# A change to a kernel

A Trainium2 kernel in Tile. Each change is traced through the code before it is run; then its result is given, and at the end why.

## The inputs

From the reference program:

~~~python
D_MODEL = 1024
BATCH = 1
SEQ = 2048
DEPTH = 1
EXPAND = 2
D_MIX = EXPAND * D_MODEL
GROUP_W = D_MIX // 2
RET_HEADS = 8
RET_HEAD_DIM = GROUP_W // RET_HEADS
CHUNK = 128
ROPE_THETA = 10000.0
POOL_WINDOWS = (2, 4, 8, 16)
N_POOL = len(POOL_WINDOWS)
POOL_C = GROUP_W // N_POOL
N_PROJ = 6
EPS = 1e-6
kernel_name = "hybrid_retention_pool_parallel_heads"
_drawn_inputs = setup_inputs
def setup_inputs(seed: int = 0) -> dict:
    key = jax.random.key(seed)
    ks = jax.random.split(key, 10)
    x = jax.random.normal(ks[0], (BATCH, SEQ, D_MODEL), jnp.float32)
    offs = jax.random.randint(ks[1], (BATCH, 1), 0, 1024, dtype=jnp.int32)
    positions = (offs + jnp.arange(SEQ, dtype=jnp.int32)[None, :]).astype(jnp.int32)
    w_in = jax.random.normal(ks[2], (DEPTH, D_MODEL, N_PROJ * GROUP_W), jnp.float32) * D_MODEL ** -0.5
    w_out = jax.random.normal(ks[3], (DEPTH, D_MIX, D_MODEL), jnp.float32) * D_MIX ** -0.5
    pool_w = jax.random.normal(ks[4], (DEPTH, N_POOL, POOL_C, POOL_C), jnp.float32) * POOL_C ** -0.5
    pool_scale = 1.0 + 0.1 * jax.random.normal(ks[5], (DEPTH, GROUP_W), jnp.float32)
    ret_norm_g = 1.0 + 0.02 * jax.random.normal(ks[6], (DEPTH, GROUP_W), jnp.float32)
    pre_norm_g = 1.0 + 0.02 * jax.random.normal(ks[7], (DEPTH, D_MODEL), jnp.float32)
    post_norm_g = 1.0 + 0.02 * jax.random.normal(ks[8], (DEPTH, D_MODEL), jnp.float32)
    return {"x": x, "positions": positions, "w_in": w_in, "w_out": w_out,
            "pool_w": pool_w, "pool_scale": pool_scale, "ret_norm_g": ret_norm_g,
            "pre_norm_g": pre_norm_g, "post_norm_g": post_norm_g}
def setup_inputs(seed=0):
    import zlib
    import numpy as np
    out = dict(_drawn_inputs(seed))
    spreads = {}
    factors = {}
    for name, (base, spread) in spreads.items():
        noise = np.random.default_rng([zlib.crc32(name.encode()), seed]).standard_normal(out[name].shape)
        drawn = base * np.exp(spread * noise) if base else spread * noise
        out[name] = __import__('jax').numpy.asarray(drawn.astype(out[name].dtype))
    for name, factor in factors.items():
        out[name] = (out[name] * factor).astype(out[name].dtype)
    return out
~~~

## The kernel

This version passes the check below. Parts that the changes do not touch are left out, as marked.

~~~python
import math
from contextlib import ExitStack
import numpy as np
import concourse.bass as bass
import concourse.tile as tile
from concourse import mybir
from concourse._compat import with_exitstack
F32 = mybir.dt.float32
F32R = mybir.dt.float32r
I32 = mybir.dt.int32
AF = mybir.ActivationFunctionType
ALU = mybir.AluOpType
P = 128
SEQ = 2048
DM = 1024
KT = DM // P
KH = KT // 2
BLK = 512
NBLK = SEQ // BLK
CPB = BLK // P
HEADS = 8
HD = 128
FT = 16
# ... lines 24 to 26 left out
HIST = 16
MAGIC = 12582912.0
RSQRT_SEED = 1597463007.0
PI_SAFE = 3.1415925
GAMMAS = [1.0 - 2.0 ** (-5.0 - h) for h in range(HEADS)]
C_ID, C_TRI, C_G2, C_EPS, C_CNT, C_INVF, C_SGN, C_HPI = 0, 128, 256, 264, 272, 336, 337, 338
C_W = 339
def _two_pi_parts():
    rest = 2.0 * math.pi
    parts = []
    for _ in range(3):
        m, e = math.frexp(rest)
        part = math.ldexp(math.floor(m * 256.0), e - 8)
        parts.append(part)
        rest -= part
    parts.append(float(np.float32(rest)))
    return parts
def _constants():
# ... lines 45 to 53 left out
    half = HD // 2
    expo = -(np.arange(half, dtype=np.float32) / np.float32(half))
    c[:, C_INVF] = np.tile(10000.0 ** expo.astype(np.float64), 2)
    c[:, C_SGN] = np.where(idx < half, -1.0, 1.0)
    c[:, C_HPI] = math.pi / 2.0
# ... lines 59 to 62 left out
def layer_kernel(ctx: ExitStack, tc: tile.TileContext, x, xt, pos, wt, wut, wo, pw, cols, postg, const, out):
    nc = tc.nc
    kp = ctx.enter_context(tc.tile_pool(name="kp", bufs=1))
    res = ctx.enter_context(tc.tile_pool(name="res", bufs=1))
    wp = ctx.enter_context(tc.tile_pool(name="wp", bufs=1))
    tmp = ctx.enter_context(tc.tile_pool(name="tmp", bufs=1))
    sml = ctx.enter_context(tc.tile_pool(name="sml", bufs=3))
    ps = ctx.enter_context(tc.tile_pool(name="ps", bufs=1, space=bass.MemoryType.PSUM))
    dr = ctx.enter_context(tc.tile_pool(name="dr", bufs=1, space=bass.MemoryType.DRAM))
    warm = kp.tile([P, 1], F32, name="warm")
    nc.vector.memset(warm, 0.0)
    nc.scalar.activation(out=warm, in_=warm, func=AF.Silu)
    cst = kp.tile([P, C_W], F32, name="cst")
    col = kp.tile([P, 3 * KT], F32, name="col")
    ones = kp.tile([P, P], F32, name="ones")
# ... lines 78 to 84 stand in the diff
    tabd = {b: dr.tile([P, 2, BLK], F32, name=f"tabd{b}", tag=f"tabd{b}") for b in (2, 3)}
    state = [kp.tile([P, HD], F32, name=f"state{h}", tag=f"state{h}") for h in range(HEADS)]
    hist = [kp.tile([P, HIST], F32, name=f"hist{f}", tag=f"hist{f}") for f in range(KT)]
    def X(name):
        return wp.tile([P, BLK], F32, name=name, tag="x", bufs=NX)
    def XH(name):
        return wp.tile([P, BLK], F32, name=name, tag="xh", bufs=NXH)
    def T(name):
        return tmp.tile([P, BLK + HIST], F32, name=name, tag="t", bufs=NT)
    def acc(name):
        return ps.tile([P, BLK], F32, name=name, tag="acc", bufs=4)
    def rps(name):
        return ps.tile([P, BLK], F32, name=name, tag="rt", bufs=4)
    def r32(ap):
        return ap.bitcast(F32R)
    def rsqrt(v, n, name):
        y = sml.tile([P, n], F32, name=f"y_{name}", tag=f"rsy{n}")
        t = sml.tile([P, n], F32, name=f"t_{name}", tag=f"rst{n}")
        nc.vector.tensor_scalar(out=y.bitcast(I32), in0=v.bitcast(I32), scalar1=-0.5, scalar2=RSQRT_SEED,
                                op0=ALU.mult, op1=ALU.add)
        for _ in range(3):
            nc.vector.scalar_tensor_tensor(out=t, in0=y, scalar=-0.5, in1=v, op0=ALU.mult, op1=ALU.mult)
            nc.vector.tensor_tensor(out=t, in0=t, in1=y, op=ALU.mult)
            nc.vector.scalar_tensor_tensor(out=y, in0=t, scalar=1.5, in1=y, op0=ALU.add, op1=ALU.mult)
        return y
    def split(hi, lo, val, eng=None):
        nc.scalar.copy(out=r32(hi), in_=val)
        (eng or nc.vector).tensor_tensor(out=r32(lo), in0=val, in1=hi, op=ALU.subtract)
    slots = []
    def slot():
        if slots:
            for stage in slots.pop(0):
                stage()
    def later(i, stage):
        while len(slots) <= i:
            slots.append([])
        slots[i].append(stage)
    class Resident:
        def __init__(self, n):
            self.n, self.raw, self.hi, self.lo = n, {}, {}, {}
        def tile(self, name):
            return res.tile([P, DM], F32, name=f"{name}_{self.n}", tag="rl", bufs=15)
        def pair(self, name):
            return [self.tile(f"{name}_{q}") for q in range(2)]
# ... lines 129 to 158 stand in the diff
                hi = res.tile([P, DM], F32, name=f"rh{p}{q}_{self.n}", tag="rh", bufs=14)
                lo = self.tile(f"rl{p}{q}")
                split(hi, lo, val[q], eng)
                self.hi[p].append(hi)
                self.lo[p].append(lo)
        def fetch(self, p, src):
            val = self.pair(f"m{p}")
            for q in range(2):
                view = src[q]
                dst = val[q] if len(view.shape) == 2 else val[q].rearrange("p (f c) -> p f c", f=2)
                nc.sync.dma_start(out=dst, in_=view)
            self.split(p, val)
    def load_h(r, b0, b1):
        b11 = r.pair("b11")
        b12 = [X(f"b12_{r.n}_{j}") for j in range(KH)]
        for q in range(2):
            nc.sync.dma_start(out=b11[q], in_=xt[b0, q])
            for j in range(2):
                nc.sync.dma_start(out=b12[2 * q + j], in_=xt[b1, q][:, j * BLK:(j + 1) * BLK])
        b22, b21 = r.pair("b22"), r.pair("b21")
        for q in range(2):
            nc.sync.dma_start(out=b22[q], in_=xt[b1, 2 + q])
# ... lines 181 to 199 stand in the diff
        src = {p: made[n, p] for p in range(1, 8) if (n, p) in made}
        if n >= 2:
            f0 = (n - 2) * KT
            src[1] = [o_view(f0, q, 0) for q in range(2)]
            src[2] = [o_view(f0 + KH, q, 0) for q in range(2)]
            src[3] = [o_view(f0 + KH, q, BLK) for q in range(2)]
        return src
    def combine_tile(n, j, b11, b12, b21, b22, keep):
        s = slice((j % 2) * BLK, (j % 2 + 1) * BLK)
        def put(p, t):
            nc.gpsimd.dma_start(out=made[n, p][j // 2][:, s], in_=t)
        def op(p, a, b, alu):
            t = T(f"c{n}{p}{j}")[:, :BLK]
            nc.vector.tensor_tensor(out=t, in0=a, in1=b, op=alu)
            put(p, t)
            return t
        if keep:
            for p, t in ((1, b11), (2, b21), (3, b22)):
                put(p, t)
        t1 = op(5, b11, b12, ALU.subtract)
        t2 = op(6, b22, t1, ALU.add)
# ... lines 221 to 230 left out
        combine_tile(1, j, t["b11"], t["b12"], t["b21"], t["b22"], True)
    def combine_o(n, j):
        f0, t = (n - 2) * KT, {}
        for name, f, c0 in (("b11", f0 + j, 0), ("b12", f0 + j, BLK), ("b22", f0 + KH + j, BLK),
                            ("b21", f0 + KH + j, 0)):
            t[name] = T(f"{name}_{n}{j}")[:, :BLK]
            nc.sync.dma_start(out=t[name], in_=wo[f, :, c0:c0 + BLK])
        combine_tile(n, j, t["b11"], t["b12"], t["b21"], t["b22"], False)
    class Unit:
# ... lines 240 to 243 left out
        def load(self):
            self.raw = {}
            def land(name, q):
                t, view = X(f"{name}_{self.name}"), self.quads[q]
                dst = t if len(view.shape) == 2 else t.rearrange("p (f t) -> p f t", f=KH)
                nc.sync.dma_start(out=dst, in_=view)
                self.raw[name] = t
                return dst
            s1 = land("S1", "21")
            s3 = land("S3", "11")
            nc.gpsimd.dma_start(out=s1, in_=self.quads["22"], accum_op=ALU.add)
            nc.gpsimd.dma_start(out=s3, in_=self.quads["21"], accum_op=ALU.add)
            for q in ("11", "12", "22"):
                land(q, q)
        def add(self, k, a, b, eng):
            t = X(f"s{k}_{self.name}")
            eng.tensor_tensor(out=t, in0=a, in1=b, op=ALU.add)
            self.raw[k] = t
        def split(self, p, k, eng=None):
            hi, lo = XH(f"h{p}_{self.name}"), X(f"l{p}_{self.name}")
            split(hi, lo, self.raw.pop(k), eng)
            self.op[p] = (hi, lo)
        def prep(self, i):
            raw = self.raw
            if i == 0:
                self.add("S2", raw["S1"], raw["11"], nc.vector)
            elif i == 1:
                self.split(1, "11")
            elif i == 2:
                self.add("S4", raw["S2"], raw["12"], nc.vector)
                self.split(6, "S2")
            elif i == 3:
                self.split(2, "12")
            elif i == 4:
                self.split(5, "S1")
            elif i == 5:
                self.split(7, "S3")
            elif i == 7:
                self.split(4, "22")
            elif i == 8:
                self.split(3, "S4")
        def product(self, p, r):
# ... lines 286 to 289 left out
            whi, wlo = self.op.pop(p)
# ... lines 291 to 317 left out
            elif p == 7:
                def c22(dst):
                    nc.vector.tensor_tensor(out=dst, in0=o, in1=self.x5, op=ALU.subtract)
# ... lines 321 to 323 left out
            elif p == 3:
                def c12(dst):
                    nc.vector.tensor_tensor(out=dst, in0=o, in1=self.u2, op=ALU.subtract)
                self.uses["12"](c12, False)
    def landed(c, in_psum, name):
        if in_psum:
            t = T(name)[:, :BLK]
            nc.scalar.copy(out=t, in_=c)
            return t
        t = T(name)[:, :BLK]
        c(t)
        return t
    def stats_rows(b, tiles):
        ss = sml.tile([P, 2 * CPB], F32, name=f"ss{b}", tag="ss", bufs=4)
        for st in range(CPB):
            for j in range(2):
                r = tiles(st, j)
# ... lines 341 to 379 stand in the diff
        nc.vector.tensor_tensor(out=v, in0=s2[:, :, 0], in1=s2[:, :, 1], op=ALU.add)
        return v
    def scale_h(b, ss, n=CPB):
        v = sml.tile([P, n], F32, name=f"ms{b}", tag=f"ms{n}")
        nc.vector.tensor_scalar(out=v, in0=ss, scalar1=1.0 / DM, scalar2=EPS, op0=ALU.mult, op1=ALU.add)
        return rsqrt(v, n, f"h{b}")
    def diagonals(b, rs):
        dg = T(f"dg{b}")
        dg3 = dg[:, :BLK].rearrange("p (s t) -> p s t", s=CPB)
        nc.vector.tensor_tensor(out=dg3, in0=ident.unsqueeze(1).broadcast_to([P, CPB, P]),
                                in1=rs.unsqueeze(2).broadcast_to([P, CPB, P]), op=ALU.mult)
        return dg
    rb = {}
    def spread_h(b, dg, keep):
        o = rps(f"rb{b}")
        nc.tensor.matmul(o, ones, dg[:, :BLK], start=True, stop=True)
        rb[b] = o
        if keep:
            rb[b] = T(f"rb{b}")[:, :BLK]
            nc.vector.tensor_copy(out=rb[b], in_=o)
    tabs = {}
    def table_tiles(b):
        tabs[b] = [tmp.tile([P, BLK], F32, name=f"{n}{b}", tag=n, bufs=2) for n in ("cos", "sin")]
        return tabs[b]
    def tables(b):
# ... lines 405 to 427 stand in the diff
    def rope(c, in_psum, b, name):
        o = T(f"rot_{name}")[:, :BLK]
        if in_psum:
            p = c
        else:
            c(o)
            p = o
        sw = T(f"sw_{name}")[:, :BLK]
        nc.scalar.copy(out=sw[0:64, :], in_=p[64:128, :])
        nc.scalar.copy(out=sw[64:128, :], in_=p[0:64, :])
        nc.vector.tensor_tensor(out=o, in0=p, in1=tabs[b][0], op=ALU.mult)
        nc.gpsimd.tensor_tensor(out=sw, in0=sw, in1=tabs[b][1], op=ALU.mult)
# ... lines 440 to 445 stand in the diff
            self.gam = GAMMAS[h] ** P
        def scores(self):
            n = self.n
            tp = rps(f"kt{n}")
            for c in chunks:
                nc.tensor.transpose(out=tp[:, c], in_=self.k[:, c], identity=ident)
            sp = rps(f"sp{n}")
            for c in chunks:
                nc.tensor.matmul(sp[:, c], self.k[:, c], self.q[:, c], start=True, stop=True)
            self.kn = T(f"kn{n}")[:, :BLK]
            nc.scalar.copy(out=self.kn, in_=tp)
            self.sT = T(f"sT{n}")[:, :BLK]
            nc.vector.scalar_tensor_tensor(out=self.sT.rearrange("p (c t) -> p c t", c=CPB),
                                           in0=sp.rearrange("p (c t) -> p c t", c=CPB),
                                           scalar=1.0 / self.gam, in1=tri4, op0=ALU.mult, op1=ALU.mult)
        def values(self):
            tp = rps(f"vt{self.n}")
            for c in chunks:
                nc.tensor.transpose(out=tp[:, c], in_=self.vT[:, c], identity=ident)
            self.v = T(f"vn{self.n}")[:, :BLK]
# ... lines 466 to 483 left out
        def outputs(self):
            n, b, h = self.n, self.b, self.h
            op = rps(f"op{n}")
            for i, c in enumerate(chunks):
                first = b == 0 and i == 0
# ... lines 489 to 491 left out
            if self.last is not None:
                nc.vector.scalar_tensor_tensor(out=state[h], in0=self.r[CPB - 1], scalar=self.gam, in1=self.last,
                                               op0=ALU.mult, op1=ALU.add)
            bst = sml.tile([P, CPB, 6], F32, name=f"bst{n}", tag="bst")
            mv = sml.tile([P, CPB, 2], F32, name=f"mv{n}", tag="mv")
            for i, c in enumerate(chunks):
                nc.vector.bn_stats(out=bst[:, i, :], in_=op[:, c])
                nc.vector.bn_aggr(out=mv[:, i, :], in_=bst[:, i, :])
            var = sml.tile([P, CPB], F32, name=f"var{n}", tag="var")
            nc.vector.tensor_scalar(out=var, in0=mv[:, :, 1], scalar1=cst[:, C_EPS + h:C_EPS + h + 1],
                                    scalar2=None, op0=ALU.add)
            rs = rsqrt(var, CPB, f"o{n}")
            self.on = T(f"on{n}")[:, :BLK]
            shift = sml.tile([P, CPB], F32, name=f"sh{n}", tag="sh")
            nc.vector.scalar_tensor_tensor(out=shift, in0=mv[:, :, 0], scalar=-1.0, in1=rs,
                                           op0=ALU.mult, op1=ALU.mult)
            for i, c in enumerate(chunks):
                nc.scalar.activation(out=self.on[:, c], in_=op[:, c], func=AF.Identity, scale=rs[:, i:i + 1],
                                     bias=shift[:, i:i + 1])
        def gated(self):
            tp = rps(f"ot{self.n}")
            for c in chunks:
# ... lines 514 to 520 stand in the diff
    def head_units(h, b0, b1):
        p0, p1 = Head(h, b0), Head(h, b1)
        def q0(c, i):
            p0.q = rope(c, i, b0, f"q{p0.n}")
        def q1(c, i):
            p1.q = rope(c, i, b1, f"q{p1.n}")
        def k0(c, i):
            p0.k = rope(c, i, b0, f"k{p0.n}")
        def k1(c, i):
            p1.k = rope(c, i, b1, f"k{p1.n}")
        def q1_last(c, i):
            q1(c, i)
            later(1, p0.scores)
            later(3, p1.scores)
        def silu(p, c, i):
            p.sg = T(f"sg{p.n}")[:, :BLK]
            if not i:
                c(p.sg)
                c = p.sg
            nc.scalar.activation(out=p.sg, in_=c, func=AF.Silu)
# ... lines 541 to 559 left out
    def pool_unit(f, b0, b1):
        g = f // 2
        win, E = WINDOWS[g], BLK + HIST
        sg, ub = {}, {}
        def gate(b):
            def use(c, i):
                t = T(f"gp{f}_{b}")[:, :BLK]
                if not i:
                    c(t)
                    c = t
                nc.scalar.activation(out=t, in_=c, func=AF.Silu)
                sg[b] = t
                mix(b)
            return use
        def values(b):
            def use(c, i):
                u = T(f"ub{f}_{b}")
                nc.scalar.copy(out=u[:, :HIST], in_=hist[f])
                if i:
                    nc.scalar.copy(out=u[:, HIST:], in_=c)
                else:
                    c(u[:, HIST:])
                nc.scalar.copy(out=hist[f], in_=u[:, BLK:])
                ub[b] = u
                mix(b)
            return use
        def mix(b):
            if b not in sg or b not in ub:
                return
            n, u = f"{f}_{b}", ub[b]
            src, step = u, 1
            while step < win:
                dst = T(f"w{n}_{step}")
                s0 = 2 * step - 1
                nc.gpsimd.tensor_tensor(out=dst[:, s0:], in0=src[:, s0:], in1=src[:, s0 - step:E - step], op=ALU.add)
                src, step = dst, 2 * step
            mx = T(f"mx{n}")[:, :BLK]
            nc.vector.scalar_tensor_tensor(out=mx, in0=src[:, HIST:], scalar=1.0 / win, in1=u[:, HIST:],
                                           op0=ALU.mult, op1=ALU.subtract)
            if b == 0:
                c0 = C_CNT + g * HIST
                nc.vector.tensor_tensor(out=mx[:, :HIST], in0=src[:, HIST:2 * HIST], in1=cst[:, c0:c0 + HIST],
                                        op=ALU.mult)
                nc.vector.tensor_tensor(out=mx[:, :HIST], in0=mx[:, :HIST], in1=u[:, HIST:2 * HIST],
# ... lines 604 to 616 stand in the diff
        rows = {"1": s, "2": s + 1}
        n = f"o{s}_{f0}"
        def place(t, q):
            j = int(q[1]) - 1
            return t[rows[q[0]]][:, j * BLK:(j + 1) * BLK]
        def store(q):
            def use(c, i):
                t = landed(c, i, f"pt{q}_{n}")
                nc.gpsimd.dma_start(out=place(part, q), in_=t)
            return use
        if not last:
            return Unit(n, quads, {q: store(q) for q in quads})
        o, parts = {}, {}
        s2 = sml.tile([P, 4], F32, name=f"s2_{n}", tag="s2")
        def fetch():
            for q in ("11", "22", "21", "12"):
                parts[q] = T(f"pt{q}_{n}")[:, :BLK]
# ... lines 634 to 652 stand in the diff
            rows_s = slice(0, 2) if nr == 2 else slice(k0, k0 + 1)
            v = sml.tile([P, nr], F32, name=f"ov{n}{k0}", tag=f"ov{nr}")
            s3 = s2.rearrange("p (s j) -> p s j", j=2)
            nc.vector.scalar_tensor_tensor(out=v, in0=s3[:, rows_s, 0], scalar=EPS, in1=s3[:, rows_s, 1],
                                           op0=ALU.add, op1=ALU.add)
            rs = rsqrt(v, nr, f"f{n}{k0}")
            for q in quads:
# ... lines 660 to 673 stand in the diff
        t = T(name)[:, :BLK]
        nc.sync.dma_start(out=t, in_=view)
        return t
    def load_fold(g):
        return {"p": landing(f"pr{g}", pw[g]),
                **{(dh, ct): landing(f"wr{g}{dh}{ct}", wut[2 * g + dh][:, ct * BLK:(ct + 1) * BLK])
                   for dh in range(2) for ct in range(2)}}
    def halves(name, val):
# ... lines 682 to 711 stand in the diff
        for h in range(HEADS):
            units += head_units(h, b0, b1)
            if h >= lead:
                units.append(pool.pop(0))
        return units + pool
    nc.vector.memset(ones, 1.0)
    for f in range(KT):
        nc.vector.memset(hist[f], 0.0)
    NS = SEQ // P
    phases = [mixer_units(0, 1, 2), mixer_units(2, 3, 2),
              [out_unit(s, 0, False) for s in range(0, NS, 2)],
              [out_unit(s, KT, True, s == NS - 2) for s in range(0, NS, 2)]]
# ... lines 724 to 747 stand in the diff
    def postg_tiles():
        for j, tag in enumerate(("cos", "sin")):
# ... lines 750 to 757 stand in the diff
              (1, last[1], 0): postg_tiles}
    for j in range(KH):
# ... lines 760 to 769 stand in the diff
        if after:
            src = sources(ph + 1)
            after.fetch(1, src[1])
        for at, p in enumerate((6, 2, 5, 7, 1, 4, 3)):
            if p != 1:
                u.product(p, r)
                if after:
                    after.fetch(p, src[p])
            elif same:
                nxt.product(1, r)
            slot()
            chores.get((ph, i, at), lambda: None)()
            if at < 2:
                u.prep(7 + at)
            if nxt is not None:
                if at < 6:
                    nxt.prep(at)
                elif n + 2 < len(line):
                    line[n + 2][2].load()
# ... lines 789 to 792 left out
def kernel(x, positions, w_in, w_out, pool_w, pool_scale, ret_norm_g, pre_norm_g, post_norm_g):
# ... lines 794 to 801 left out
    wut = win[:, 4, :].reshape(2, BLK, 4, 2, P).transpose(2, 0, 4, 3, 1).reshape(KT, P, DM)
    pw = np.asarray(pool_w).reshape(4, 2, P, 256).transpose(0, 2, 1, 3).reshape(4, P, BLK)
# ... lines 804 to 819 left out
~~~

## The check

Each version is built for the chip and then run in the instruction-level simulator with its race detector on. The run must end, and the outputs must be finite and agree with the reference within bounds. A version can fail by a data race, a semaphore race, a deadlock, NaN or inf, wrong values, a read of memory that it has not written, or a refusal by the build. The simulator fills memory that was never written with NaN and refuses most reads of bytes that still belong to an earlier tile. Tile gives a tile its slot at its first write; tiles of one tag take their slots in the order in which the code first writes them, while other ready work may be reordered; a deadlock over slots is found when the kernel is built. The race detector takes semaphore waits and drains, with what follows from them, as order. Queue order serves between TensorE's matmuls and transposes, except in the row-tile case below; on another engine it does not order a compute instruction's write after an earlier compute instruction's read, whatever the distance. It also counts as data races, when nothing orders them, two engines on one PSUM bank and 32-partition quadrant, reads included; two matmuls from different row tiles of one tiling mode into one bank and quadrant; and two Pool instructions in which different Q7 cores both read or both write the same 16 partitions, the cores being counted from each operand's start partition. A wait on an engine's compute instruction covers its earlier compute instructions. Most reads of SBUF or PSUM bytes last written under another tensor's name are refused, padding included.

## Change 1, to the kernel above

~~~diff
--- before.py
+++ after.py
@@ -78,7 +78,7 @@
     ident = cst[:, C_ID:C_ID + P]
     tri4 = cst[:, C_TRI:C_TRI + P].unsqueeze(1).broadcast_to([P, CPB, P])
     wf = [dr.tile([P, DM], F32, name=f"wf{f}", tag=f"wf{f}") for f in range(KT)]
-    yd = [dr.tile([P, FT, BLK], F32, name=f"yd{b}", tag=f"yd{b}") for b in range(NBLK)]
+    yd = [dr.tile([P, CPB, FT, P], F32, name=f"yd{b}", tag=f"yd{b}") for b in range(NBLK)]
     part = [dr.tile([P, DM], F32, name=f"part{s}", tag=f"part{s}") for s in range(SEQ // P)]
     made = {(n, p): [dr.tile([P, DM], F32, name=f"made{n}{p}{q}", tag=f"made{n}{p}{q}") for q in range(2)]
             for n, ps_ in ((1, range(1, 8)), (2, (4, 5, 6, 7)), (3, (4, 5, 6, 7))) for p in ps_}
@@ -129,30 +129,6 @@
         def at(self, p, j):
             s = slice((j % 2) * BLK, (j % 2 + 1) * BLK)
             return r32(self.hi[p][j // 2][:, s]), r32(self.lo[p][j // 2][:, s])
-        def combine(self, b11, b12, b21, b22):
-            def op(eng, name, a, b, alu):
-                t = self.pair(name)
-                for q in range(2):
-                    if b is b12 or a is b12:
-                        for j in range(2):
-                            s = slice(j * BLK, (j + 1) * BLK)
-                            aa = a[2 * q + j] if a is b12 else a[q][:, s]
-                            bb = b[2 * q + j] if b is b12 else b[q][:, s]
-                            eng.tensor_tensor(out=t[q][:, s], in0=aa, in1=bb, op=alu)
-                    else:
-                        eng.tensor_tensor(out=t[q], in0=a[q], in1=b[q], op=alu)
-                return t
-            t1 = op(nc.gpsimd, "t1", b11, b12, ALU.subtract)
-            t2 = op(nc.vector, "t2", b22, t1, ALU.add)
-            self.split(1, b11)
-            t4 = op(nc.vector, "t4", b21, t2, ALU.subtract)
-            self.split(6, t2)
-            t3 = op(nc.gpsimd, "t3", b12, b22, ALU.subtract)
-            self.split(2, b21)
-            self.split(5, t1)
-            self.split(7, t3)
-            self.split(4, t4, nc.gpsimd)
-            self.split(3, b22)
         def split(self, p, val, eng=None):
             self.hi[p], self.lo[p] = [], []
             for q in range(2):
@@ -181,19 +157,6 @@
         for q in range(2):
             nc.sync.dma_start(out=b21[q], in_=xt[b0, 2 + q])
         return b11, b12, b21, b22
-    def resident_h(r, loaded, b0, b1):
-        b11, b12, b21, b22 = loaded
-        def scale(ap, k, b):
-            nc.vector.scalar_tensor_tensor(out=ap, in0=ap, scalar=col[:, k:k + 1], in1=rb[b],
-                                           op0=ALU.mult, op1=ALU.mult)
-        half = [slice(j * BLK, (j + 1) * BLK) for j in range(2)]
-        for j in range(KH):
-            scale(b11[j // 2][:, half[j % 2]], j, b0)
-            scale(b12[j], j, b1)
-        for t, b in ((b22, b1), (b21, b0)):
-            for j in range(KH):
-                scale(t[j // 2][:, half[j % 2]], KH + j, b)
-        r.combine(b11, b12, b21, b22)
     def o_view(f, q, c0):
         return wo[f + 2 * q:f + 2 * q + 2, :, c0:c0 + BLK].rearrange("f p c -> p f c")
     def sources(n):
@@ -341,39 +304,6 @@
                 nc.sync.dma_start(out=r, in_=x[b * BLK + st * P:b * BLK + (st + 1) * P, j * BLK:(j + 1) * BLK])
                 nc.scalar.activation(out=r, in_=r, func=AF.Square, accum_out=ss[:, 2 * st + j:2 * st + j + 1])
         return ss
-    def first_stats(loaded):
-        b11, b12, b21, b22 = loaded
-        ss, total = rps("ss"), {}
-        def square(name, src, w):
-            t = res.tile([P, DM], F32, name=name, tag="rh", bufs=14)[:, :w]
-            nc.scalar.activation(out=t, in_=src, func=AF.Square)
-            return t
-        def add(b, t):
-            if b in total:
-                nc.vector.tensor_tensor(out=t, in0=t, in1=total[b], op=ALU.add)
-            total[b] = t
-        def pair(b, q, tiles):
-            add(b, square(f"sq{b}_{tiles[q].tensor.name}", tiles[q], DM))
-        for q in range(2):
-            pair(0, q, b11)
-            for j in range(2):
-                t = square(f"sq1_{q}{j}", b12[2 * q + j], BLK)
-                if (1, "h") in total:
-                    nc.vector.tensor_tensor(out=t, in0=t, in1=total[1, "h"], op=ALU.add)
-                total[1, "h"] = t
-        for q in range(2):
-            pair(1, q, b22)
-        for q in range(2):
-            pair(0, q, b21)
-        for b in (1, 0):
-            t = total[b]
-            nc.vector.tensor_tensor(out=t[:, :BLK], in0=t[:, :BLK], in1=t[:, BLK:], op=ALU.add)
-            if b:
-                nc.vector.tensor_tensor(out=t[:, :BLK], in0=t[:, :BLK], in1=total[1, "h"], op=ALU.add)
-            for c in range(CPB):
-                nc.tensor.matmul(ss[:, CPB * b + c:CPB * b + c + 1], t[:, c * P:(c + 1) * P], ones[:, 0:1],
-                                 start=True, stop=True)
-        return ss[:, :2 * CPB]
     def row_sums(b, ss):
         v = sml.tile([P, CPB], F32, name=f"rs{b}", tag="rs")
         s2 = ss.rearrange("p (s j) -> p s j", j=2)
@@ -405,23 +335,14 @@
         pi = T(f"pos{b}")[:, :BLK].bitcast(I32)
         nc.sync.dma_start(out=pi, in_=pos[:, b * BLK:(b + 1) * BLK].broadcast_to([P, BLK]))
         ang, kk = T(f"ang{b}")[:, :BLK], T(f"kk{b}")[:, :BLK]
-        nc.vector.tensor_scalar(out=ang, in0=pi, scalar1=cst[:, C_INVF:C_INVF + 1], scalar2=None, op0=ALU.mult)
-        nc.vector.tensor_scalar(out=kk, in0=ang, scalar1=1.0 / (2.0 * math.pi), scalar2=MAGIC,
-                                op0=ALU.mult, op1=ALU.add)
-        nc.vector.tensor_scalar(out=kk, in0=kk, scalar1=MAGIC, scalar2=None, op0=ALU.subtract)
-        for c in _two_pi_parts():
-            nc.vector.scalar_tensor_tensor(out=ang, in0=kk, scalar=-c, in1=ang, op0=ALU.mult, op1=ALU.add)
-        nc.vector.tensor_scalar(out=ang, in0=ang, scalar1=PI_SAFE, scalar2=-PI_SAFE, op0=ALU.min, op1=ALU.max)
-        if b in tabd:
-            cs, sn = T(f"cd{b}")[:, :BLK], T(f"sd{b}")[:, :BLK]
-        else:
-            cs, sn = table_tiles(b)
+        for step in angles(pi, ang, kk):
+            step()
+        cs, sn = T(f"cd{b}")[:, :BLK], T(f"sd{b}")[:, :BLK]
         nc.scalar.activation(out=sn, in_=ang, func=AF.Sin, scale=cst[:, C_SGN:C_SGN + 1])
         nc.scalar.activation(out=kk, in_=ang, func=AF.Abs)
         nc.scalar.activation(out=cs, in_=kk, func=AF.Sin, scale=-1.0, bias=cst[:, C_HPI:C_HPI + 1])
-        if b in tabd:
-            for i, t in enumerate((cs, sn)):
-                nc.gpsimd.dma_start(out=tabd[b][:, i, :], in_=t)
+        for i, t in enumerate((cs, sn)):
+            nc.gpsimd.dma_start(out=tabd[b][:, i, :], in_=t)
     def fetch_tables(b):
         for i, t in enumerate(table_tiles(b)):
             nc.sync.dma_start(out=t, in_=tabd[b][:, i, :])
@@ -440,6 +361,8 @@
         nc.vector.tensor_tensor(out=o, in0=o, in1=sw, op=ALU.add)
         return o
     chunks = [slice(c * P, (c + 1) * P) for c in range(CPB)]
+    def put_y(b, f, t):
+        nc.gpsimd.dma_start(out=yd[b][:, :, f, :], in_=t.rearrange("p (c t) -> p c t", c=CPB))
     class Head:
         def __init__(self, h, b):
             self.h, self.b, self.n = h, b, f"{h}_{b}"
@@ -514,7 +437,7 @@
                 nc.tensor.transpose(out=tp[:, c], in_=self.on[:, c], identity=ident)
             nc.vector.scalar_tensor_tensor(out=self.sg, in0=tp, scalar=col[:, KT + self.h:KT + self.h + 1],
                                            in1=self.sg, op0=ALU.mult, op1=ALU.mult)
-            nc.gpsimd.dma_start(out=yd[self.b][:, self.h, :], in_=self.sg)
+            put_y(self.b, self.h, self.sg)
     def w_quads(f1, f2):
         lo, hi = slice(0, BLK), slice(BLK, 2 * BLK)
         return {"11": f1[:, lo], "12": f1[:, hi], "21": f2[:, lo], "22": f2[:, hi]}
@@ -604,13 +527,12 @@
                                         op=ALU.subtract)
             nc.vector.scalar_tensor_tensor(out=mx, in0=mx, scalar=col[:, 2 * KT + f:2 * KT + f + 1], in1=sg[b],
                                            op0=ALU.mult, op1=ALU.mult)
-            nc.gpsimd.dma_start(out=yd[b][:, KT + f, :], in_=mx)
+            put_y(b, KT + f, mx)
         return Unit(f"up{f}_{b0}", w_quads(wf[f], wt[4 * HEADS + f]),
                     {"11": values(b0), "12": values(b1), "21": gate(b0), "22": gate(b1)})
     pg = []
     def y_quads(s, f0):
-        b, c0 = s // CPB, (s % CPB) * P
-        return [yd[b][:, f0 + KH * k:f0 + KH * (k + 1), c0:c0 + P] for k in range(2)]
+        return [yd[s // CPB][:, s % CPB, f0 + KH * k:f0 + KH * (k + 1), :] for k in range(2)]
     def out_unit(s, f0, last, final=False):
         a1, a2 = y_quads(s, f0), y_quads(s + 1, f0)
         quads = {"11": a1[0], "12": a1[1], "21": a2[0], "22": a2[1]}
@@ -634,19 +556,32 @@
                 nc.sync.dma_start(out=parts[q], in_=place(part, q))
         def adjust(q, t):
             nc.gpsimd.tensor_tensor(out=t, in0=t, in1=parts[q], op=ALU.subtract)
+        def square(q):
+            k = 2 * (int(q[0]) - 1) + int(q[1]) - 1
+            nc.scalar.activation(out=parts[q], in_=o[q], func=AF.Square, scale=1.0 / 32.0, accum_out=s2[:, k:k + 1])
         def total(q):
+            def use(c, i):
+                o[q] = landed(c, i, f"ot{q}_{n}")
+                nc.gpsimd.dma_start(out=o[q], in_=place(part, q), accum_op=ALU.add)
+                def sq():
+                    parts[q] = T(f"sq{q}_{n}")[:, :BLK]
+                    square(q)
+                later(2, sq)
+                if q == "12":
+                    later(2, lambda: finish(("11", "22", "21", "12")))
+            return use
+        def total_last(q):
             def use(c, i):
                 t = o[q] = T(f"ot{q}_{n}")[:, :BLK]
                 if i:
                     nc.vector.tensor_tensor(out=t, in0=c, in1=parts[q], op=ALU.add)
                 else:
                     c(t)
-                k = 2 * (int(q[0]) - 1) + int(q[1]) - 1
-                nc.scalar.activation(out=parts[q], in_=t, func=AF.Square, scale=1.0 / 32.0, accum_out=s2[:, k:k + 1])
-                if final and q == "21":
+                square(q)
+                if q == "21":
                     finish(("22", "21"))
                 elif q == "12":
-                    finish(("11", "12") if final else ("11", "22", "21", "12"))
+                    finish(("11", "12"))
             return use
         def finish(quads):
             k0, nr = int(quads[0][0]) - 1, len(quads) // 2
@@ -660,14 +595,21 @@
                 k, j = (int(q[0]) - 1 if nr == 2 else 0), int(q[1]) - 1
                 t = o[q]
                 row = rows[q[0]]
-                xr = T(f"xr{q}_{n}")[:, :BLK]
-                nc.sync.dma_start(out=xr, in_=x[row * P:(row + 1) * P, j * BLK:(j + 1) * BLK])
+                spot = (slice(row * P, (row + 1) * P), slice(j * BLK, (j + 1) * BLK))
+                if final:
+                    xr = T(f"xr{q}_{n}")[:, :BLK]
+                    nc.sync.dma_start(out=xr, in_=x[spot])
                 nc.vector.scalar_tensor_tensor(out=t, in0=t, scalar=rs[:, k:k + 1], in1=pg[j],
                                                op0=ALU.mult, op1=ALU.mult)
-                eng = nc.vector if final and q == "12" else nc.gpsimd
-                eng.tensor_tensor(out=t, in0=t, in1=xr, op=ALU.add)
-                nc.sync.dma_start(out=out[row * P:(row + 1) * P, j * BLK:(j + 1) * BLK], in_=t)
-        u = Unit(n, quads, {q: total(q) for q in quads})
+                if final:
+                    eng = nc.vector if q == "12" else nc.gpsimd
+                    eng.tensor_tensor(out=t, in0=t, in1=xr, op=ALU.add)
+                else:
+                    nc.gpsimd.dma_start(out=t, in_=x[spot], accum_op=ALU.add)
+                nc.sync.dma_start(out=out[spot], in_=t)
+        if not final:
+            return Unit(n, quads, {q: total(q) for q in quads})
+        u = Unit(n, quads, {q: total_last(q) for q in quads})
         u.fetch, u.adjust = fetch, adjust
         return u
     def landing(name, view):
@@ -682,30 +624,33 @@
         hi, lo = (T(f"{name}{k}")[:, :BLK] for k in "hl")
         split(hi, lo, val, nc.gpsimd)
         return hi, lo
-    def fold_pool_weights(g, raw):
-        phi, plo = halves(f"p{g}", raw["p"])
-        fold = {}
+    def fold_half(g, dh, pool, raw, fold):
+        phi, plo = pool
+        w = [halves(f"w{g}{dh}{ct}", raw[dh, ct]) for ct in range(2)]
+        for j in range(2):
+            fold[j] = T(f"wf{g}{j}{dh}")[:, :BLK]
+        for kk in range(2):
+            o = rps(f"wf{g}_{dh}{kk}")
+            for e in range(2):
+                for ct in range(2):
+                    whi, wlo = w[ct]
+                    d0 = (2 * kk + e) * P
+                    ds = slice(d0, d0 + P)
+                    cs = slice(ct * 256, (ct + 1) * 256)
+                    oe = o[:, e * 256:(e + 1) * 256]
+                    nc.tensor.matmul(oe, r32(whi[:, ds]), r32(phi[:, cs]), start=(ct == 0), stop=False)
+                    nc.tensor.matmul(oe, r32(whi[:, ds]), r32(plo[:, cs]), start=False, stop=False)
+                    nc.tensor.matmul(oe, r32(wlo[:, ds]), r32(phi[:, cs]), start=False, stop=(ct == 1))
+            for j in range(2):
+                nc.scalar.copy(out=fold[j][:, kk * 256:(kk + 1) * 256].rearrange("p (e c) -> p e c", e=2),
+                               in_=o.rearrange("p (e c) -> p e c", e=2)[:, :, j * P:(j + 1) * P])
+        for j in range(2):
+            nc.gpsimd.dma_start(out=wf[2 * g + j][:, dh * BLK:(dh + 1) * BLK], in_=fold[j])
+    def fold_pool_weights(g):
+        raw, fold = load_fold(g), {}
+        pool = halves(f"p{g}", raw["p"])
         for dh in range(2):
-            w = [halves(f"w{g}{dh}{ct}", raw[dh, ct]) for ct in range(2)]
-            for j in range(2):
-                fold[j] = T(f"wf{g}{j}{dh}")[:, :BLK]
-            for kk in range(2):
-                o = acc(f"wf{g}_{dh}{kk}")
-                for e in range(2):
-                    for ct in range(2):
-                        whi, wlo = w[ct]
-                        d0 = (2 * kk + e) * P
-                        ds = slice(d0, d0 + P)
-                        cs = slice(ct * 256, (ct + 1) * 256)
-                        oe = o[:, e * 256:(e + 1) * 256]
-                        nc.tensor.matmul(oe, r32(whi[:, ds]), r32(phi[:, cs]), start=(ct == 0), stop=False)
-                        nc.tensor.matmul(oe, r32(whi[:, ds]), r32(plo[:, cs]), start=False, stop=False)
-                        nc.tensor.matmul(oe, r32(wlo[:, ds]), r32(phi[:, cs]), start=False, stop=(ct == 1))
-                for j in range(2):
-                    nc.scalar.copy(out=fold[j][:, kk * 256:(kk + 1) * 256].rearrange("p (e c) -> p e c", e=2),
-                                   in_=o.rearrange("p (e c) -> p e c", e=2)[:, :, j * P:(j + 1) * P])
-            for j in range(2):
-                nc.gpsimd.dma_start(out=wf[2 * g + j][:, dh * BLK:(dh + 1) * BLK], in_=fold[j])
+            fold_half(g, dh, pool, raw, fold)
     def mixer_units(b0, b1, lead):
         units = []
         pool = [pool_unit(f, b0, b1) for f in range(KT)]
@@ -724,24 +669,146 @@
     line = [(ph, i, u) for ph, units in enumerate(phases) for i, u in enumerate(units)]
     last = {ph: len(units) - 1 for ph, units in enumerate(phases)}
     sides = [Resident(n) for n in range(4)]
+    def angles(pi, ang, kk):
+        def op(f, *a, **k):
+            return lambda: f(*a, **k)
+        ts, stt = nc.vector.tensor_scalar, nc.vector.scalar_tensor_tensor
+        return [op(ts, out=ang, in0=pi, scalar1=cst[:, C_INVF:C_INVF + 1], scalar2=None, op0=ALU.mult),
+                op(ts, out=kk, in0=ang, scalar1=1.0 / (2.0 * math.pi), scalar2=MAGIC, op0=ALU.mult, op1=ALU.add),
+                op(ts, out=kk, in0=kk, scalar1=MAGIC, scalar2=None, op0=ALU.subtract),
+                *[op(stt, out=ang, in0=kk, scalar=-c, in1=ang, op0=ALU.mult, op1=ALU.add) for c in _two_pi_parts()],
+                op(ts, out=ang, in0=ang, scalar1=PI_SAFE, scalar2=-PI_SAFE, op0=ALU.min, op1=ALU.max)]
     def first():
+        r, U, V = sides[0], line[0][2], line[1][2]
+        def wide(name):
+            return res.tile([P, DM], F32, name=name, tag="rh", bufs=14)
+        half = [slice(j * BLK, (j + 1) * BLK) for j in range(2)]
         nc.sync.dma_start(out=cst, in_=const)
-        tables(0)
-        r = sides[0]
-        raws = load_h(r, 0, 1)
+        pi, ang, kk = wide("pi").bitcast(I32), wide("ang"), wide("kk")
+        nc.sync.dma_start(out=pi, in_=pos[:, :DM].broadcast_to([P, DM]))
+        b11, b12, b21, b22 = load_h(r, 0, 1)
         nc.sync.dma_start(out=col, in_=cols)
-        fold = load_fold(0)
-        line[0][2].load()
-        ss = first_stats(raws)
-        tables(1)
-        fold_pool_weights(0, fold)
-        rs = scale_h("f", ss, 2 * CPB)
+        U.load()
+        raw, folded = load_fold(0), {}
+        turn = angles(pi, ang, kk)
+        def square(name, src):
+            w = src.shape[-1]
+            t = wide(name)[:, :w]
+            nc.scalar.activation(out=t, in_=src, func=AF.Square)
+            return t
+        def add(a, b):
+            nc.vector.tensor_tensor(out=a, in0=a, in1=b, op=ALU.add)
+        def columns(t, b):
+            for c in range(CPB):
+                nc.tensor.matmul(ss[:, CPB * b + c:CPB * b + c + 1], t[:, c * P:(c + 1) * P], ones[:, 0:1],
+                                 start=True, stop=True)
+        ss = rps("ss")
+        for step in turn[:3]:
+            step()
+        t0 = square("q0", b11[0])
+        t1 = square("q1", b12[0])
+        u = square("q2", b12[1])
+        add(t1, u)
+        turn[3]()
+        u = square("q3", b11[1])
+        add(t0, u)
+        turn[4]()
+        for j in (2, 3):
+            add(t1, square(f"q{2 + j}", b12[j]))
+        turn[5]()
+        t2, u = square("q6", b22[0]), square("q7", b22[1])
+        add(t2, u)
+        add(t2[:, half[0]], t2[:, half[1]])
+        add(t1, t2[:, half[0]])
+        columns(t1, 1)
+        for q in range(2):
+            add(t0, square(f"q{8 + q}", b21[q]))
+        add(t0[:, half[0]], t0[:, half[1]])
+        columns(t0, 0)
+        turn[6]()
+        rs = scale_h("f", ss[:, :2 * CPB], 2 * CPB)
+        dg = wide("dg")
+        nc.vector.tensor_tensor(out=dg.rearrange("p (s t) -> p s t", s=2 * CPB),
+                                in0=ident.unsqueeze(1).broadcast_to([P, 2 * CPB, P]),
+                                in1=rs.unsqueeze(2).broadcast_to([P, 2 * CPB, P]), op=ALU.mult)
         for b in range(2):
-            spread_h(b, diagonals(b, rs[:, CPB * b:CPB * (b + 1)]), False)
-        resident_h(r, raws, 0, 1)
-        for k in range(6):
-            line[0][2].prep(k)
-        fold_pool_weights(1, load_fold(1))
+            rb[b] = rps(f"rb{b}")
+            nc.tensor.matmul(rb[b], ones, dg[:, half[b]], start=True, stop=True)
+        turn[7]()
+        U.prep(0)
+        U.prep(1)
+        pool = halves("p0", raw["p"])
+        fold_half(0, 0, pool, raw, folded)
+        def scale(ap, k, b):
+            nc.vector.scalar_tensor_tensor(out=ap, in0=ap, scalar=col[:, k:k + 1], in1=rb[b],
+                                           op0=ALU.mult, op1=ALU.mult)
+        def two(eng, name, a, b, alu):
+            t = r.pair(name)
+            for q in range(2):
+                if b12 in (a, b):
+                    for j in range(2):
+                        aa = a[2 * q + j] if a is b12 else a[q][:, half[j]]
+                        bb = b[2 * q + j] if b is b12 else b[q][:, half[j]]
+                        eng.tensor_tensor(out=t[q][:, half[j]], in0=aa, in1=bb, op=alu)
+                else:
+                    eng.tensor_tensor(out=t[q], in0=a[q], in1=b[q], op=alu)
+            return t
+        for j in range(KH):
+            scale(b11[j // 2][:, half[j % 2]], j, 0)
+        r.split(1, b11)
+        fold_half(0, 1, pool, raw, folded)
+        U.product(1, r)
+        for j in range(KH):
+            scale(b12[j], j, 1)
+        t1 = two(nc.gpsimd, "t1", b11, b12, ALU.subtract)
+        U.prep(2)
+        U.prep(3)
+        for j in range(KH):
+            scale(b21[j // 2][:, half[j % 2]], KH + j, 0)
+        r.split(2, b21)
+        sides_trig(ang, kk)
+        for j in range(KH):
+            scale(b22[j // 2][:, half[j % 2]], KH + j, 1)
+        t2 = two(nc.vector, "t2", b22, t1, ALU.add)
+        t3 = two(nc.gpsimd, "t3", b12, b22, ALU.subtract)
+        r.split(6, t2)
+        U.product(2, r)
+        U.prep(4)
+        r.split(5, t1)
+        U.product(6, r)
+        t4 = two(nc.vector, "t4", b21, t2, ALU.subtract)
+        raw = load_fold(1)
+        U.product(5, r)
+        pool = halves("p1", raw["p"])
+        U.prep(5)
+        r.split(7, t3)
+        V.load()
+        U.product(7, r)
+        U.prep(7)
+        r.split(4, t4)
+        fold_half(1, 0, pool, raw, folded)
+        U.product(4, r)
+        U.prep(8)
+        r.split(3, b22)
+        V.prep(0)
+        V.prep(1)
+        fold_half(1, 1, pool, raw, folded)
+        U.product(3, r)
+        V.prep(2)
+        V.prep(3)
+        V.product(1, r)
+        V.prep(4)
+        V.prep(5)
+        line[2][2].load()
+    def sides_trig(ang, kk):
+        half = [slice(j * BLK, (j + 1) * BLK) for j in range(2)]
+        t = [table_tiles(b) for b in range(2)]
+        for b in range(2):
+            nc.scalar.activation(out=t[b][1], in_=ang[:, half[b]], func=AF.Sin, scale=cst[:, C_SGN:C_SGN + 1])
+        nc.scalar.activation(out=kk, in_=ang, func=AF.Abs)
+        for b in range(2):
+            nc.scalar.activation(out=t[b][0], in_=kk[:, half[b]], func=AF.Sin, scale=-1.0,
+                                 bias=cst[:, C_HPI:C_HPI + 1])
     def stats_next(b):
         ss = stats_rows(b, lambda st, j: T(f"xs{b}_{st}{j}")[:, :BLK])
         later(4, lambda: spread_h(b, diagonals(b, scale_h(b, row_sums(b, ss))), True))
@@ -750,8 +817,8 @@
             t = tmp.tile([P, BLK], F32, name=f"pg{j}", tag=tag, bufs=2)
             nc.sync.dma_start(out=t, in_=postg[:, j * BLK:(j + 1) * BLK].broadcast_to([P, BLK]))
             pg.append(t)
-    chores = {(0, 1, 0): lambda: fold_pool_weights(2, load_fold(2)),
-              (0, 2, 0): lambda: fold_pool_weights(3, load_fold(3)),
+    chores = {(0, 1, 0): lambda: fold_pool_weights(2),
+              (0, 2, 0): lambda: fold_pool_weights(3),
               (0, 4, 0): lambda: stats_next(2), (0, 5, 0): lambda: stats_next(3),
               (0, 7, 0): lambda: tables(2), (0, 8, 0): lambda: tables(3),
               (0, last[0], 0): lambda: fetch_tables(2), (0, last[0], 1): lambda: fetch_tables(3),
@@ -760,10 +827,11 @@
         chores[0, 10 + 3 * j, 1] = lambda j=j: combine_h(j, 2, 3)
         chores[1, 4 + 2 * j, 1] = lambda j=j: combine_o(2, j)
         chores[1, 13 + 2 * j, 1] = lambda j=j: combine_o(3, j)
-    first()
-    line[1][2].load()
-    line[0][2].product(1, sides[0])
+    with tc.manual_schedule():
+        first()
     for n, (ph, i, u) in enumerate(line):
+        if n == 0:
+            continue
         nxt = line[n + 1][2] if n + 1 < len(line) else None
         r, same = sides[ph], i < last[ph]
         after = None if same or ph + 1 == len(phases) else sides[ph + 1]
~~~

### Trace

1. The hunks, in order.
 - `yd`: DRAM shape becomes `[P, CPB, FT, P]`.
 - `Resident.combine`, `resident_h` and `first_stats` are removed (tags `rl`, `rh`, PSUM `rt`).
 - `tables`: angle steps come from `angles(...)`, and results always go to `tabd`.
 - `put_y`: replaces the two stores to `yd`; `y_quads` is re-indexed.
 - `out_unit`: `total` accumulates by DMA from `part`; `total_last` keeps the old form for the final unit; `finish` adds `x` by an accumulating DMA unless final.
 - `fold_half`: PSUM tag `acc` becomes `rt`.
 - `first()`: rewritten with `wide` tiles in `rh`, splits and products interleaved, `V` work, and a 1024-wide angle computation.
 - `sides_trig`: writes tables 0 and 1.
 - Chores and main loop: `n == 0` skipped, `first()` placed under `tc.manual_schedule()`.

2. Does the new `yd` layout agree between writer and reader? `put_y` writes `yd[b][:, :, f, :]`, shape [128,4,128], from `t` viewed as `p (c t) -> p c t`: token c*128+t lands at [c, f, t]. `y_quads` reads `[:, s % CPB, f0+4k : f0+4k+4, :]`. For s=0, f0=0, k=0 that is c=0, features 0..3, shape [128,4,128]. For s=15, f0=8, k=1 it is block 3, c=3, features 12..15. `Unit.load` views its tile as `p (f t)` with f=KH=4. The indices match.

3. Are the accumulating DMAs legal? Both are issued from `nc.gpsimd`, and the Trainium skill on DMA ties accumulate to that queue. Each destination is an SBUF tile (`o[q]`, `t`), and source and destination are F32. In `total`, `landed` writes `o[q]` in full before the accumulate; Tile tracks both through the tile. No wide cast and no PSUM operand appears. Closed.

4. Does `total` have its sources? `square(q)` writes `parts[q]`, a fresh `T` tile, and reads `o[q]`. `finish` is queued after the four `sq` stages if "12" is the last total. The product order 6,2,5,7,1,4,3 puts p=3, that is "12", last. Closed by `later(2, ...)` appending in order.

5. Does `rh` (14 slots) hold in `first()`? First writes: pi, ang, kk, ten squares, dg, then the `hi` pairs. pi ends at `turn[0]`, and dg ends at the two `rb` matmuls. At `r.split(1)` and `r.split(2)`, ang and kk plus 4 `hi` make 6 live. `sides_trig` then reads ang and kk for the last time, before `r.split(6)`. Afterwards 7*2 = 14 `hi` tiles fill the tag exactly. It fits.

6. Does PSUM tag `rt` (4 slots) hold? `ss` ends at the `tensor_scalar` in `scale_h`. rb0 and rb1 stay live to the b21 and b22 scales; `fold_half(0, ...)` cycles `o` through the other two, each freed by its own scalar copies. It holds.

7. Does `rl` (15 slots) hold? The users are `self.pair` for raws and t1..t4, and the `lo` tile in each pass of `split`. First, the old order, to test the accounting against 15:
 - raws b11, b22, b21: 6
 - t1: 8, t2: 10
 - split 1 lo: 12; b11 is done: 10
 - t4: 12
 - split 6 adds 2 and ends t2: 12
 - t3: 14 (b22, b21, t1, t4, t3, lo1, lo6)
 - split 2, q=0: 15; b21[0] is then done, so q=1 also peaks at 15.
 The constant 15 is thus exactly met by the old order, where t4 had read t2 before split 6.

8. The new order, same accounting.
 - raws: 6.
 - `r.split(1, b11)`: lo1 makes 8. b11 stays, since t1 reads it.
 - `t1 = two(nc.gpsimd, "t1", b11, b12, ...)`: 10; b11 is then done: 8.
 - `r.split(2, b21)`: lo2 makes 10. b21 stays, since `t4 = two(nc.vector, "t4", b21, t2, ...)` reads it.
 - `t2`: 12. `t3`: 14.
 Live now, two each: b22 (for `r.split(3, b22)`), b21 (t4), lo1 (`V.product(1, r)`), t1 (`r.split(5, t1)`), lo2 (`U.product(2, r)` and later units), t2, t3 (`r.split(7, t3)`).

9. `r.split(6, t2)`, q=0: lo6_0 takes slot 15. Is t2[0] free after that split? No: t4 reads both halves of t2, and t4 is written three statements after split 6. q=1: lo6_1 is the 16th tile and has no slot.

10. Can anything release one first? b21 and t2 wait for t4, whose own two tiles are in `rl` and are first written after lo6_1. t1 waits for split 5, whose lo5 tiles come after. t3 waits for split 7, and b22 for split 3, both after. lo1 and lo2 serve later products. b12 sits in tag `x`, and ang, kk and dg in `rh`, so none of them gives an `rl` slot. Tiles of one tag take slots in code order, so reordering ready work does not help, with or without `manual_schedule`. Every route to a release passes through a tile queued behind lo6_1.

11. Remaining places, briefly. The `x` and `t` tags depend on NX and NT, which stand in left-out lines, so their totals cannot be formed. `tables(2)` and `tables(3)` write `tabd` under keys 2 and 3, which exist. The tables for blocks 0 and 1 come from `sides_trig`, with 512-wide halves of a 1024-wide angle tile. The effect of `manual_schedule` on timing is not needed for step 10.

12. Weighing: the layout, accumulate and PSUM suspicions close. The `rl` demand of 16 tiles against `bufs=15` is certain on every schedule and is met while slots are assigned, before any data moves. The forecast is a slot deadlock found at build, at the second `lo` tile of split 6.

Verdict before the run: it deadlocks (chance of passing: 4 in 100).

### Result

The version deadlocked.

~~~text
DeadlockException: Deadlock detected!
Tile rl61_0_472 (needed by I-474, InstTensorTensor from kernel.py::112) is waiting for a slot of tag 'rl' of pool 'res' (bufs=15); all of that tag's slots are held by b21_0_0_195, b21_1_0_196, b22_0_0_193, b22_1_0_194, rl10_0_348, rl11_0_352, rl20_0_437, rl21_0_441, rl60_0_468, t1_0_0_416, t1_1_0_417, t2_0_0_457, t2_1_0_458, t3_0_0_461, t3_1_0_462.
If the tiles on a line above must be live at the same time, raise bufs= for their tag or give some of them another tag.
  line 884, in kernel: with tile.TileContext(nc) as tc:
~~~

## Trying a fix

Step 9 found it, with the holders of step 8: `rl61_0_472` is the second `lo` tile of `r.split(6, t2)`, and the fifteen names are those holders plus `rl60_0_468`. The repair must let `t4` read `b21` and `t2` before that split, as step 7's order did.

~~~diff
--- before.py
+++ after.py
@@ -771,4 +771,5 @@
             scale(b22[j // 2][:, half[j % 2]], KH + j, 1)
         t2 = two(nc.vector, "t2", b22, t1, ALU.add)
+        t4 = two(nc.vector, "t4", b21, t2, ALU.subtract)
         t3 = two(nc.gpsimd, "t3", b12, b22, ALU.subtract)
         r.split(6, t2)
@@ -777,5 +778,4 @@
         r.split(5, t1)
         U.product(6, r)
-        t4 = two(nc.vector, "t4", b21, t2, ALU.subtract)
         raw = load_fold(1)
         U.product(5, r)
~~~

With `t4` after `t2`, `rl` goes 12, 14, then 12 as `b21` ends; `t3` makes 14. Each half of splits 6, 5, 7, 4 and 3 reaches 15 and releases its source, so 15 slots suffice. The values of `t4` are unchanged. The risk is a hidden second fault: the `x` and `t` totals, and `U.product(2, r)` before `U.product(6, r)`, rest on left-out lines. Chance of passing: 77 in 100.

The patched version deadlocked.

~~~text
DeadlockException: Deadlock detected!
Tile w301l_1171 (needed by I-1173, InstTensorTensor from kernel.py::112) is waiting for a slot of tag 't' of pool 'tmp' (bufs=16); all of that tag's slots are held by kn0_1_1007, on0_0_1092, p3h_1162, p3l_1163, rot_q0_1_744, sT0_1_1009, sg0_0_1057, sg0_1_994, u2_qk1_0_1143, vn0_1_1150, w300h_1166, w300l_1167, w301h_1170, wr301_1156, wr310_1158, wr311_1160.
Tile b_vg1_0_1468 (needed by I-1469, InstMatmult from kernel.py::259) is waiting for a slot of tag 'acc' of pool 'ps' (bufs=4); all of that tag's slots are held by a_qk1_0_1026, a_vg1_0_1387, b_qk1_0_1129, c_qk1_0_1301.
Tile h4_vg1_0_1498 (needed by I-1500, InstTensorCopy from kernel.py::111) is waiting for a slot of tag 'xh' of pool 'wp' (bufs=6); all of that tag's slots are held by h2_vg1_0_1383, h3_qk1_0_1293, h4_qk1_0_1250, h5_vg1_0_1402, h6_vg1_0_1318, h7_vg1_0_1425.
[cut]
~~~

### A second try, on top of the first

The first fault is gone: no printed line names `rl`; a second one shows (the message is cut). `w301l` of `fold_pool_weights(3)` needs a `t` slot. Of the 16, eight are the fold's (`p3h`, `p3l`, three halves, three raws) and eight the mixer's. Two of those, `on0_0` and `sg0_0`, end in `gated` of head 0, block 0, which is written later but takes no `t` tile, only `ot0_0` in `rt`. The change moved the fold's `o` from `acc` to `rt`, so `ot0_0` queues behind `wf3_10`, whose first matmul needs `w310h`, which queues in `t` behind `w301l`: a cycle. With `acc` that stage could likely go ahead. The `acc` and `xh` lines likely follow from it. The chores' folds, 2 and 3, need `acc` again; those in `first()` got their slots and keep `rt`.

~~~diff
--- before.py
+++ after.py
@@ -625,5 +625,5 @@
         split(hi, lo, val, nc.gpsimd)
         return hi, lo
-    def fold_half(g, dh, pool, raw, fold):
+    def fold_half(g, dh, pool, raw, fold, bank=rps):
         phi, plo = pool
         w = [halves(f"w{g}{dh}{ct}", raw[dh, ct]) for ct in range(2)]
@@ -631,5 +631,5 @@
             fold[j] = T(f"wf{g}{j}{dh}")[:, :BLK]
         for kk in range(2):
-            o = rps(f"wf{g}_{dh}{kk}")
+            o = bank(f"wf{g}_{dh}{kk}")
             for e in range(2):
                 for ct in range(2):
@@ -651,5 +651,5 @@
         pool = halves(f"p{g}", raw["p"])
         for dh in range(2):
-            fold_half(g, dh, pool, raw, fold)
+            fold_half(g, dh, pool, raw, fold, acc)
     def mixer_units(b0, b1, lead):
         units = []
~~~

Once `gated` can precede the fold's `o`, `on0_0` and `sg0_0` release two slots: 14 held, `w301l` makes 15, `wr301` ends, and the two `fold` tiles make 16. `acc` is used in the chores as in the passing version. The risks are stages in left-out lines that take `rt` before `ot0_0`, the missing `slot()` after `U.product(3, r)`, and a later fault in the `total` path or the cut lines. Chance of passing: 68 in 100.

The patched version passed the check.

The run confirms that both moves together clear the build and the check, in the simulator and not on a chip. They cure both slot cycles for the check; `t4` now precedes `t3`, and the folds of the chores give up the move to `rt`. The first try's "The repair must let `t4` read `b21` and `t2` before that split" is too strict: with `t3` written after `t4` instead, split 6 would start from 12 tiles and reach only 14. That `gated` is "written later" rests on left-out lines. "2 and 3, need `acc` again" is too strict: that `rt` closes a cycle is shown for 3 alone, and with the `t` slots full as here; fold 2 got its slots in `rt`.

## Why change 1 failed

The task's rule decides both faults: tiles of one tag take slots in the order in which the code first writes them. In `rl`, `combine` was protected by writing `t4` before `self.split(6, t2)`, so that split released `t2`. In the second fault the rule crosses two tags: a stage written later may release a `t` slot only if its own `rt` tile is not queued behind the waiting work. Folds in `acc` kept `rt` clear.

On a chip. The build stops while the instructions are being ordered, so no program exists and nothing reaches a chip.

The trace in hindsight. Steps 7 to 10 decided the first fault, and their count of 16 tiles against 15 slots holds. Step 7's 12 at split 1 is one too high: `b11[0]` ends before the second `lo` tile, so the peak there is 11. The 10 after it stands.

Step 9 is false in a detail: "t4 is written three statements after split 6". It is the fifth statement after it, behind `U.product(2, r)`, `U.prep(4)`, `r.split(5, t1)` and `U.product(6, r)`. The conclusion is unaffected.

Step 6 counted `rt` within `first()` and closed with "It holds". It did not follow the folds of the chores, where the tag change made a second cycle with `t`. Step 12's closing of the PSUM suspicions is false for the same reason.

Step 11 left tags `x` and `t` open because NX and NT are not printed. The first deadlock hid the second, which later showed that `t` has 16 slots.

To carry over. When a change moves reads and splits of tiles that share a tag with few slots, recount the live tiles at each first write in code order. Where all slots are held, check that at least one holder's remaining uses can all run without the waiting tile and without a tile queued behind it. When a tile moves to another tag, check also, at every call, whether the releases that its own work waits for need a tile queued behind it there.
